# A change to a kernel

A Trainium2 kernel in raw Bass. Each change is traced through the code before it is run; then its result is given, and at the end why.

## The inputs

From the reference program:

~~~python
D_MODEL = 1024
BATCH = 1
SEQ = 2048
DEPTH = 1
HEAD_DIM = 64
MIX_WIDTH = D_MODEL
RWKV_WIDTH = MIX_WIDTH // 2
ATTN_WIDTH = MIX_WIDTH - RWKV_WIDTH
RWKV_HEADS = RWKV_WIDTH // HEAD_DIM
ATTN_Q_HEADS = ATTN_WIDTH // HEAD_DIM
ATTN_KV_HEADS = 2
ATTN_GROUP = ATTN_Q_HEADS // ATTN_KV_HEADS
DECAY_LORA = 64
ICLR_LORA = 64
GATE_LORA = 128
N_DIRS = 2
WINDOW = 128
BLOCK = 128
REL_BUCKETS = 32
REL_MAX_DIST = 128
D_FF = ((8 * D_MODEL // 3 + 127) // 128) * 128
CONV_WIDTH = 3
NORM_EPS = 1e-6
LNX_EPS = 64e-5
RWKV_SPLITS = [RWKV_WIDTH, 2 * RWKV_WIDTH, 3 * RWKV_WIDTH,
               3 * RWKV_WIDTH + DECAY_LORA, 3 * RWKV_WIDTH + DECAY_LORA + ICLR_LORA]
RWKV_COLS = 3 * RWKV_WIDTH + DECAY_LORA + ICLR_LORA + GATE_LORA
KV_COLS = ATTN_KV_HEADS * HEAD_DIM
ATTN_COLS = ATTN_WIDTH + 2 * KV_COLS
N_IN = RWKV_COLS + ATTN_COLS
kernel_name = "hybrid_rwkv7_swa_convglu_encoder"
_drawn_inputs = setup_inputs
def setup_inputs(seed: int = 0) -> dict:
    key = jax.random.key(seed)
    ks = jax.random.split(key, 26)
    L, C = DEPTH, RWKV_WIDTH
    nrm = lambda k, shape, s: jax.random.normal(k, shape, jnp.float32) * s
    return {
        "x": nrm(ks[0], (BATCH, SEQ, D_MODEL), 1.0),
        "g_mix": 1.0 + nrm(ks[1], (L, D_MODEL), 0.02),
        "w_in": nrm(ks[2], (L, D_MODEL, N_IN), D_MODEL ** -0.5),
        "mu_prev": jax.random.uniform(ks[3], (L, RWKV_COLS), jnp.float32, 0.0, 0.5),
        "mu_next": jax.random.uniform(ks[4], (L, RWKV_COLS), jnp.float32, 0.0, 0.5),
        "w0": jax.random.uniform(ks[5], (L, N_DIRS, C), jnp.float32, -6.5, -1.0),
        "w2": nrm(ks[6], (L, N_DIRS, DECAY_LORA, C), 0.1),
        "a0": nrm(ks[7], (L, N_DIRS, C), 0.3),
        "a2": nrm(ks[8], (L, N_DIRS, ICLR_LORA, C), 0.5 * ICLR_LORA ** -0.5),
        "g2": nrm(ks[9], (L, GATE_LORA, C), GATE_LORA ** -0.5),
        "k_k": 0.85 + nrm(ks[10], (L, C), 0.05),
        "k_a": 1.0 + nrm(ks[11], (L, C), 0.05),
        "r_k": nrm(ks[12], (L, RWKV_HEADS, HEAD_DIM), 0.1),
        "lnx_w": 1.0 + nrm(ks[13], (L, C), 0.02),
        "lnx_b": nrm(ks[14], (L, C), 0.01),
        "q_gain": 1.0 + nrm(ks[15], (L, HEAD_DIM), 0.02),
        "k_gain": 1.0 + nrm(ks[16], (L, HEAD_DIM), 0.02),
        "rel_bias": nrm(ks[17], (REL_BUCKETS, ATTN_Q_HEADS), 0.3),
        "sink": nrm(ks[18], (L, ATTN_Q_HEADS), 0.5),
        "w_out": nrm(ks[19], (L, MIX_WIDTH, D_MODEL), MIX_WIDTH ** -0.5),
        "g_ffn": 1.0 + nrm(ks[20], (L, D_MODEL), 0.02),
        "w_up": nrm(ks[21], (L, D_MODEL, 2 * D_FF), D_MODEL ** -0.5),
        "conv_w": nrm(ks[22], (L, CONV_WIDTH, 2 * D_FF), CONV_WIDTH ** -0.5),
        "conv_b": nrm(ks[23], (L, 2 * D_FF), 0.01),
        "w_down": nrm(ks[24], (L, D_FF, D_MODEL), D_FF ** -0.5),
    }
def setup_inputs(seed=0):
    import zlib
    import numpy as np
    out = dict(_drawn_inputs(seed))
    spreads = {}
    factors = {'g_mix': 3.504,
     'w2': 4.276,
     'lnx_w': 28.062,
     'lnx_b': 60.821,
     'q_gain': 8.0,
     'k_gain': 8.0,
     'rel_bias': 7.87,
     'sink': 8.0,
     'g_ffn': 12.647,
     'conv_b': 24.917}
    for name, (base, spread) in spreads.items():
        noise = np.random.default_rng([zlib.crc32(name.encode()), seed]).standard_normal(out[name].shape)
        drawn = base * np.exp(spread * noise) if base else spread * noise
        out[name] = __import__('jax').numpy.asarray(drawn.astype(out[name].dtype))
    for name, factor in factors.items():
        out[name] = (out[name] * factor).astype(out[name].dtype)
    return out
~~~

## The kernel

This version passes the check below. Parts that the changes do not touch are left out, as marked.

~~~python
from contextlib import ExitStack
import numpy as np
import concourse.bass as bass
from concourse import mybir
ALU = mybir.AluOpType
ACT = mybir.ActivationFunctionType
AX_X = mybir.AxisListType.X
F32 = mybir.dt.float32
F32R = mybir.dt.float32r
P = 128
T = 2048
DM = 1024
KD = DM // P
NT = 512
TN = T // NT
HD = 64
# ... lines 17 to 19 left out
AH = 8
# ... lines 21 to 28 left out
CONST_COLS = dict(ident=128, heads_ones=128, all_ones=128)
# ... lines 30 to 36 left out
def host_constants():
# ... lines 38 to 42 left out
    parts = dict(
        ident=p == q, heads_ones=same, all_ones=np.ones((128, 128)),
# ... lines 45 to 58 left out
def semaphores(nc, ctx, phase, names):
    return {n: ctx.enter_context(nc.semaphore(f"{phase}_{n}")) for n in names}
# ... lines 61 to 69 left out
def load_bias(K, sp, loaded):
    rows = K.bias_rows
    for a in range(P // STEP):
        src = bass.AP(rows.tensor, P - 1 + a * (512 - STEP), [[511, STEP], [BIAS_COPIES * 512, AH], [1, 3 * P]])
        sp.dma_start(K.bias[a * STEP:(a + 1) * STEP], src).then_inc(loaded, 16)
def load_q(K, sp, b, loaded):
    half = AH // 2
    for j in range(2):
        rows = slice(HD * j, HD * j + HD)
        sp.dma_start(K.q[rows, b % 2, half * j:half * j + half],
                     K.q_dram[rows, :, b * P:(b + 1) * P]).then_inc(loaded, 16)
def first_block(nc, K):
# ... lines 82 to 87 left out
    with ExitStack() as ctx:
        sb = lambda n, s, t=F32: ctx.enter_context(nc.sbuf_tensor("first_" + n, s, t))
        ps = lambda n, s: ctx.enter_context(nc.psum_tensor("first_" + n, s, F32))
        S = semaphores(nc, ctx, "first", [
            "const_in", "rb_in", "ones_set", "bias_row", "bias_copied", "bias_out", "gained"]
            + [f"x_in{k}" for k in range(KD)] + ["q_saved0", "q_saved1", "q_in", "bias_in"]
            + ["x_squared", "x_summed", "x_rooted", "x_inverted", "scaled", "high", "low",
               "w_in0", "w_in1", "w_hi", "w_lo", "projected", "copied", "squared", "summed", "rooted", "inverted", "normed",
# ... lines 96 to 108 left out
        p_proj = ps("p_proj", [P, 2, NT])
        p_heads = ps("p_heads", [P, 2, NT])
        p_v = ps("p_v", [P, 2, NT])
        p_ss = ps("p_ss", [P, NT])
        p_row = ps("p_row", [P, NT])
        early = K.v_tok.rearrange("p b t -> p (b t)")
        onehot, outside, row = early[0:32, 0:512], early[0:1, 512:1024], early[0:AH, 1024:1536]
        toks = lambda n: slice(n * NT, (n + 1) * NT)
        is_qk = lambda g: g >= 0 and g % MT < QK
        qk_count = lambda g: g // MT * QK + min(g % MT, QK)
        def done(eng, name, n):
            if n > 0:
                eng.wait_ge(S[name], n)
# ... lines 122 to 124 left out
        with nc.Block() as block:
# ... lines 126 to 169 left out
            def _(pe):
# ... lines 171 to 182 left out
                def turn_v(g):
                    n = g // MT
                    done(pe, "copied", g + 1)
                    done(pe, "v_copied", n - 1)
                    for t in range(NT // P):
                        mm = pe.transpose(p_v[:, n % 2, t * P:(t + 1) * P], raw[:, g % 2, t * P:(t + 1) * P],
                                          K.const("ident"))
                    mm.then_inc(S["turned"], 1)
                def body(g, n, m):
                    done(pe, "w_lo", g + 1)
                    done(pe, "copied", g - 1)
                    if is_qk(g - 2):
                        done(pe, "squared", qk_count(g - 2) + 1)
                    for k in range(KD):
                        if m == 0:
                            done(pe, "low", n * KD + k + 1)
                        mm = product(pe, p_proj[:, g % 2], w_hi[:, g % 2, k], w_lo[:, g % 2, k],
                                     K.h_hi[:, k, toks(n)], K.h_lo[:, k, toks(n)], k == 0, k == KD - 1)
                    mm.then_inc(S["projected"], 1)
# ... lines 202 to 215 left out
            def _(act):
# ... lines 217 to 231 left out
                def split(g):
                    done(act, f"w_in{g % 2}", 16 * (g // 2 + 1))
                    done(act, "projected", g - 1)
                    nc.scalar.copy(w_hi[:, g % 2], w[:, g % 2]).then_inc(S["w_hi"], 1)
                def head_root(g):
# ... lines 237 to 239 left out
                    nc.scalar.activation(head_inv[:, g % 2], p_heads[:, g % 2], ACT.Sqrt, scale=1.0 / HD,
                                         bias=K.vec("eps")).then_inc(S["rooted"], 1)
                def copy_v(g):
# ... lines 243 to 246 left out
                    nc.scalar.copy(K.v_tok[:, n * (NT // P):(n + 1) * (NT // P)].rearrange("p a d -> p (a d)"),
                                   p_v[:, n % 2]).then_inc(S["v_copied"], 1)
                def take(g):
# ... lines 250 to 257 left out
                    nc.scalar.copy(raw[:, g % 2], p_proj[:, g % 2]).then_inc(S["copied"], 1)
# ... lines 259 to 284 left out
                tt = nc.gpsimd.tensor_tensor
                def scale(n, ks):
                    for k in ks:
                        done(pool, "x_inverted", n + 1)
                        tt(xt[:, k], xt[:, k], inv[:, :], ALU.mult).then_inc(S["scaled"], 1)
                def split(g):
                    done(pool, "w_hi", g + 1)
                    tt(w_lo[:, g % 2], w[:, g % 2], w_hi[:, g % 2].bitcast(F32), ALU.subtract).then_inc(
                        S["w_lo"], 1)
                split(0)
                scale(0, range(KD))
                def body(g, n, m):
                    if g + 1 < ITEMS:
                        split(g + 1)
                    if n + 1 < TN and m >= 3:
                        scale(n + 1, SCALE[m])
                slots(pool, body)
            @block.vector
            def _(dve):
                def invert(n):
                    done(dve, "x_rooted", n + 1)
                    nc.vector.reciprocal(inv[:, :], inv[:, :]).then_inc(S["x_inverted"], 1)
                def low(n, ks):
                    for k in ks:
                        done(dve, "high", n * KD + k + 1)
                        nc.vector.scalar_tensor_tensor(
                            out=K.h_lo[:, k, toks(n)], in0=xt[:, k], scalar=K.vec("g_mix", k),
                            in1=K.h_hi[:, k, toks(n)].bitcast(F32), op0=ALU.mult,
                            op1=ALU.subtract).then_inc(S["low"], 1)
                def normed(g):
                    n, m, i = g // MT, g % MT, qk_count(g)
                    done(dve, "rooted", i + 1)
                    nc.vector.reciprocal(head_inv[:, g % 2], head_inv[:, g % 2]).then_inc(S["inverted"], 1)
                    done(dve, "inverted", i + 1)
                    done(dve, "copied", g + 1)
                    to = K.k_t[:, toks(n)] if m == QK - 1 else raw[:, g % 2]
                    gain = K.vec("k_gain") if m == QK - 1 else q_gain[:, :]
                    nc.vector.scalar_tensor_tensor(out=to, in0=raw[:, g % 2], scalar=gain, in1=head_inv[:, g % 2],
                                                   op0=ALU.mult, op1=ALU.mult).then_inc(S["normed"], 1)
                nc.vector.memset(one_row[:, :], 1.0).then_inc(S["ones_set"], 1)
                dve.wait_ge(S["const_in"], 32)
                nc.vector.tensor_scalar(q_gain[:, :], K.vec("q_gain"), -HD ** -0.5, None, ALU.mult).then_inc(
                    S["gained"], 1)
                dve.wait_ge(S["gained"], 1)
                invert(0)
                dve.wait_ge(S["bias_row"], 1)
                nc.vector.tensor_scalar(row, p_row[0:AH, :], -1.0, None, ALU.mult).then_inc(S["bias_copied"], 1)
                low(0, range(KD))
                def body(g, n, m):
                    if n + 1 < TN and m == 3:
                        invert(n + 1)
                    if n + 1 < TN and m >= 4:
                        low(n + 1, HIGH[m])
                    if g >= 1 and is_qk(g - 1):
                        normed(g - 1)
                slots(dve, body)
        end_phase(nc, S)
def end_phase(nc, sems):
    nc.clear_and_free_semaphores(list(sems.values()))
    nc.all_engine_barrier()
def attention_block(nc, K):
    HH = AH // 2
    HW = HH // 2
    W = 3 * P
    ITEMS = NB * AH
    PB = 2 * HH
    GROUPS = ITEMS // HH
    SCALE, TURN, WEIGH = 5, 7, 9
    with ExitStack() as ctx:
        sb = lambda n, s: ctx.enter_context(nc.sbuf_tensor("attention_" + n, s, F32))
        ps = lambda n, s: ctx.enter_context(nc.psum_tensor("attention_" + n, s, F32))
        S = semaphores(nc, ctx, "attention", [
            "q_in0", "q_in1", "w_in", "w_hi", "w_lo", "sink_set", "end_sink", "scored", "biased", "exped", "inverted",
            "scaled_pool", "scaled_dve", "turned", "copied_even", "copied_odd", "weighed", "out_copied",
            "out_saved0", "out_saved1"])
        bias, q = K.bias, K.q
        s_sb = sb("s", [P, AH, W + 1])
        prob = sb("prob", [P, PB, W + 1])
        prob_t = sb("prob_t", [P, 2, 3, HH, P])
        least, den, inv = (sb(n, [P, 2, AH]) for n in ("least", "den", "inv"))
# ... lines 365 to 376 stand in the diff
            return (P if b == 0 else 0, 2 * P if b == NB - 1 else W)
        def done(eng, name, n):
            if n > 0:
                eng.wait_ge(S[name], n)
        def copied(eng, i):
            if i >= 0:
                done(eng, "copied_odd" if i % 2 else "copied_even", i // 2 + 1)
        def scaled(eng, i):
            if i % HH == HH - 1:
                done(eng, "scaled_dve", i // HH + 1)
            else:
                done(eng, "scaled_pool", i // HH * (HH - 1) + i % HH + 1)
        def slots(eng, *stages):
            last = max(lag for lag, _ in stages)
            for i in range(ITEMS + last):
                for lag, stage in stages:
                    if 0 <= i - lag < ITEMS:
                        stage(*items[i - lag])
        with nc.Block() as block:
            @block.sync
            def _(sp):
                def load(b):
                    done(sp, "scored", (b - 1) * AH)
                    load_q(K, sp, b, S[f"q_in{b % 2}"])
                for b in range(NB):
                    if b + 2 < NB:
                        load(b + 2)
                    if b == NB - 1:
                        done(sp, "biased", ITEMS)
                        sp.dma_start(K.rwkv_w[:, :, :], K.d["w_rwkv"][0]).then_inc(S["w_in"], 16)
                    for s in range(2):
                        sp.wait_ge(S["out_copied"], 2 * b + s + 1)
                        for odd in range(2):
                            for j in range(2):
                                to = K.attn_out[rows(odd), 2 * j + s, b * P:(b + 1) * P]
                                sp.dma_start(to, o_t[rows(j), b % 2, HW * s + odd]).then_inc(
                                    S[f"out_saved{b % 2}"], 16)
                for j in range(2):
                    sp.wait_ge(S[f"out_saved{j}"], 128 * (NB // 2))
            @block.tensor
            def _(pe):
                def score(i, b, h):
                    if i % 2:
                        return
                    lo, hi = window(b)
                    if h == 0:
                        done(pe, f"q_in{b % 2}", 32 * (b // 2))
                    done(pe, "biased", i - 1)
                    for i, b, h in items[i:i + 2]:
                        pe.matmul(p_s[:, i % 3, lo:hi], q[rows(i % 2), b % 2, h],
                                  K.k_t[rows(i % 2), b * P - P + lo:b * P - P + hi], start=True,
                                  stop=True).then_inc(S["scored"], 1)
# ... lines 429 to 438 stand in the diff
                    if not last_of_group(i):
                        return
                    copied(pe, i - 1)
                    copied(pe, i)
                    g = i // HH
# ... lines 444 to 450 stand in the diff
                slots(pe, (0, score), (TURN, turn), (WEIGH, weigh))
            def copy_turned(eng, copy, i, b, name):
# ... lines 453 to 460 stand in the diff
                ops.tensor_scalar(prob[:, i % PB, lo:hi], prob[:, i % PB, lo:hi], inv[:, b % 2, h:h + 1], None,
                                  ALU.mult).then_inc(S[name], 1)
            @block.scalar
            def _(act):
                done(act, "sink_set", 1)
                def exp(i, b, h):
                    lo, hi = window(b)
                    done(act, "biased", i + 1)
                    done(act, "turned", i - PB + 1)
                    done(act, "inverted", i // HH - 3)
                    if b == NB - 1:
                        done(act, "end_sink", i % AH + 1)
                    nc.scalar.activation(prob[:, i % PB, lo:hi + 1], s_sb[:, h, lo:hi + 1], ACT.Exp, scale=-1.0,
                                         bias=least[:, b % 2, h:h + 1],
                                         accum_out=den[:, b % 2, h:h + 1]).then_inc(S["exped"], 1)
                def copy(i, b, h):
                    if i % 2 == 0:
                        copy_turned(act, nc.scalar.copy, i, b, "copied_even")
                def copy_out(i, b, h):
                    if last_of_group(i):
# ... lines 481 to 487 stand in the diff
                        nc.scalar.copy(K.rwkv_hi[:, :, :], K.rwkv_w[:, :, :]).then_inc(S["w_hi"], 1)
                slots(act, (1, exp), (TURN + 1, copy), (WEIGH, split), (WEIGH + 1, copy_out))
            @block.gpsimd
            def _(pool):
                def scale(i, b, h):
                    if not last_of_group(i):
                        scale_rows(pool, nc.gpsimd, i, b, h, "scaled_pool")
                slots(pool, (SCALE, scale))
            @block.vector
            def _(dve):
                nc.vector.tensor_scalar(nsink[:, :], K.vec("sink"), -1.0, None, ALU.mult)
                nc.vector.tensor_scalar(s_sb[:, :, W], K.vec("sink"), -1.0, None, ALU.mult).then_inc(
                    S["sink_set"], 1)
                dve.wait_ge(S["sink_set"], 1)
                def score(i, b, h):
                    lo, hi = window(b)
                    done(dve, "scored", i + 1)
                    done(dve, "exped", i - AH + 1)
                    if b == NB - 1:
                        nc.vector.tensor_copy(s_sb[:, h, hi:hi + 1], nsink[:, h:h + 1]).then_inc(
                            S["end_sink"], 1)
                    nc.vector.tensor_tensor_reduce(
                        s_sb[:, h, lo:hi], p_s[:, i % 3, lo:hi], bias[:, h, lo:hi], 1.0, nsink[:, h:h + 1],
                        ALU.add, ALU.min, least[:, b % 2, h:h + 1]).then_inc(S["biased"], 1)
                def invert(i, b, h):
                    if last_of_group(i):
                        first = i // HH % 2 * HW
                        halves = lambda x: x[:, b % 2].rearrange("p (j h) -> p j h", j=2)[:, :, first:first + HW]
                        done(dve, "exped", i + 1)
                        if b >= 2:
                            scaled(dve, i - 2 * AH - 1)
                            scaled(dve, i - 2 * AH)
                        nc.vector.reciprocal(halves(inv), halves(den)).then_inc(
                            S["inverted"], 1)
                def copy(i, b, h):
                    if i % 2:
                        copy_turned(dve, nc.vector.tensor_copy, i, b, "copied_odd")
                def scale(i, b, h):
                    if last_of_group(i):
                        scale_rows(dve, nc.vector, i, b, h, "scaled_dve")
                def split(i, b, h):
                    if i == ITEMS - 1:
                        done(dve, "w_hi", 1)
                        nc.vector.tensor_tensor(K.rwkv_lo[:, :, :], K.rwkv_w[:, :, :], K.rwkv_hi[:, :, :].bitcast(F32),
                                                ALU.subtract).then_inc(S["w_lo"], 1)
                slots(dve, (0, score), (2, invert), (SCALE - 2, scale), (TURN + 1, copy), (WEIGH, split))
        end_phase(nc, S)
def rwkv_project_block(nc, K):
    RKV = 3 * RU
    with ExitStack() as ctx:
        sb = lambda n, s, t=F32: ctx.enter_context(nc.sbuf_tensor("rwkv_project_" + n, s, t))
        S = semaphores(nc, ctx, "rwkv_project", ["padded", "keep_a", "keep_set", "w_in", "w_hi", "w_lo"]
                       + [f"{n}{b}" for b in range(2)
                          for n in ("projected", "copied", "mixed0", "mixed1", "mixed2", "stored")]
                       + ["lora_copied", "lora_in", "w0_in"])
        w_hi = [K.rwkv_hi, sb("w_hi1", [P, KD, P], F32R)]
        w_lo = [K.rwkv_lo, sb("w_lo1", [P, KD, P], F32R)]
        mix = [sb("mix0", [P, T])]
        sb("ahead", [P, 3 * KD * P])
        w = K.rwkv_w
        mix.append(sb("mix1", [P, T]))
        raw = sb("raw_pad", [P, 2, T + 2])
        keep = sb("keep", [P, R_TILES])
        p_proj = ctx.enter_context(nc.psum_tensor("p_rwkv", [P, 2, TN, NT], F32))
        w_dram = K.d["w_rwkv"].rearrange("m p k c -> p m (k c)")
        store = K.rkv.rearrange("c p m t -> p m c t")
        mu_p, mu_n = K.vec("mu_prev"), K.vec("mu_next")
        with nc.Block() as block:
            @block.sync
            def _(sp):
                def load(m):
                    sp.dma_start(w[:, :, :].rearrange("p k c -> p (k c)"),
                                 w_dram[:, bass.ds(m, 1), :]).then_inc(S["w_in"], 16)
                sp.sem_inc(S["w_in"], 16)
                load(1)
                sp.wait_ge(S["lora_in"], 16)
                for d in range(2):
                    first = K.vec_at["w0"][0] + d * RU
                    for u in range(RU):
                        sp.dma_start(K.lora[64:65, d, u * P:(u + 1) * P],
                                     K.d["vecs"][:, first + u:first + u + 1].rearrange("p o -> o p"),
# ... lines 569 to 589 left out
            def _(pe):
                def tile(g, b, first, last):
                    pe.wait_ge(S["w_lo"], g * 2 + b + 1)
                    for n in range(TN):
                        if not first:
                            pe.wait_ge(S[f"copied{b}"], (g - 1) * TN + n + 1)
                        toks = slice(n * NT, (n + 1) * NT)
                        for k in range(KD):
                            mm = product(pe, p_proj[:, b, n], w_hi[b][:, k], w_lo[b][:, k],
                                         K.h_hi[:, k, toks], K.h_lo[:, k, toks], k == 0, k == KD - 1)
                        mm.then_inc(S[f"projected{b}"], 1)
                pairs(pe, tile)
            @block.scalar
            def _(act):
                def split(m, b):
                    act.wait_ge(S["w_in"], m * 16 + 16)
                    nc.scalar.copy(w_hi[b][:, :, :], w[:, :, :]).then_inc(S["w_hi"], 1)
# ... lines 607 to 609 left out
                def tile(g, b, first, last):
                    if b == 0:
                        if not first:
# ... lines 613 to 617 left out
                    for n in range(TN):
                        act.wait_ge(S[f"projected{b}"], g * TN + n + 1)
                        if n == 0 and not first:
                            act.wait_ge(S[f"mixed2{b}"], g)
                        nc.scalar.copy(raw[:, b, 1 + n * NT:1 + (n + 1) * NT],
                                       p_proj[:, b, n]).then_inc(S[f"copied{b}"], 1)
                        if last and b == 1 and n == 1:
                            act.wait_ge(S["mixed20"], R_TILES // 2)
                            nc.scalar.activation(K.xw[0:64, :], mix[0][0:64], ACT.Tanh).then_inc(S["lora_copied"], 1)
                            nc.scalar.copy(K.xw[64:128, :], mix[0][64:128]).then_inc(S["lora_copied"], 1)
                pairs(act, tile)
            @block.vector
            def _(dve):
# ... lines 631 to 641 left out
                def tile(g, b, first, last):
# ... lines 643 to 645 left out
                    if last and b:
                        mixed(g, b, m, K.xg, slice(0, T - NT - 1), TN - 1, 1)
                        mixed(g, b, m, K.xg, slice(T - NT - 1, T), TN, 2)
                    else:
                        mixed(g, b, m, mix[b][:, :], slice(0, T), TN, 1, not first)
                def mixed(g, b, m, to, at, quarters, nth, reused=False):
                    here, left, right = (slice(at.start + j, at.stop + j) for j in (1, 0, 2))
                    dve.wait_ge(S[f"copied{b}"], g * TN + quarters)
# ... lines 654 to 668 left out
GATE = {n: slice(RU * j, RU * j + RU) for j, n in enumerate(GATES)}
def gates_block(nc, K):
# ... lines 671 to 678 left out
    with ExitStack() as ctx:
        sb = lambda n, s: ctx.enter_context(nc.sbuf_tensor("gates_" + n, s, F32))
        ps = lambda n, s: ctx.enter_context(nc.psum_tensor("gates_" + n, s, F32))
        S = semaphores(nc, ctx, "gates", [
            "tok_lora", "iclr_lora", "ss", "csum", "sig", "iclr", "sq", "log", "inv", "row", "kk", "b1",
            "ones", "less", "csum_out", "keep", "kd", "kn", "w_in", "k_in0", "k_in1", "saved0", "saved1"])
# ... lines 685 to 695 left out
        p_tok = ps("p_tok", [P, 2, RW])
        p_iclr = ps("p_iclr", [P, 2, NT])
        p_csum = ps("p_csum", [P, 2, RU, P])
        p_ss = ps("p_ss", [P, 2, NT])
# ... lines 700 to 702 left out
        def done(eng, name, n):
            if n > 0:
                eng.wait_ge(S[name], n)
# ... lines 706 to 708 left out
        with nc.Block() as block:
            @block.sync
            def _(sp):
# ... lines 712 to 719 left out
                for n in range(TN):
                    def save(first, last):
                        at = slice(group(first) * L, (group(last) + RU) * L)
                        sp.dma_start(dst[:, n * CN:(n + 1) * CN, at],
                                     out[:, n % 2, :, group(first):group(last) + RU].rearrange(
# ... lines 725 to 758 left out
            def _(pe):
# ... lines 760 to 765 left out
                def running(g, n, i, d, t):
                    done(pe, "sig", g + 1)
                    done(pe, "csum_out", g - 1)
                    for u in range(RU):
                        mm = pe.matmul(p_csum[:, g % 2, u], sig[:, g % 2, u * P:(u + 1) * P], tri[:, d],
                                       start=True, stop=True)
                    mm.then_inc(S["csum"], 1)
# ... lines 773 to 838 left out
            def _(dve):
# ... lines 840 to 842 left out
                def copy_row(n):
                    at = slice(n * NT, (n + 1) * NT)
# ... lines 845 to 881 left out
def recurrence_block(nc, K):
# ... lines 883 to 892 left out
    with ExitStack() as ctx:
        def sb(n, *s):
            return [ctx.enter_context(nc.sbuf_tensor(f"rec_{n}{d}", [P, *s], F32)) for d in range(2)]
        def one(n, *s):
            return ctx.enter_context(nc.sbuf_tensor("rec_" + n, [P, *s], F32))
        S = {}
# ... lines 899 to 928 left out
        W = one("W", BL, BL)
# ... lines 930 to 936 left out
        bank = [[ctx.enter_context(nc.psum_tensor(f"rec_bank{j}{d}", [P, RU, P], F32)) for j in range(4)]
                for d in range(2)]
# ... lines 939 to 946 left out
        problems = lambda c, d: slice((c % GROUP * 2 + d) * RU, (c % GROUP * 2 + d) * RU + RU)
        HALVES = [slice(0, 64), slice(64, 128)]
        DIRS = range(2)
        def done(eng, name, d, n):
            if n > 0:
                eng.wait_ge(S[name][d], n)
# ... lines 953 to 957 left out
        def solve(eng, ops, g, i):
# ... lines 959 to 967 left out
            for b in range(BL - 1):
                if not before < share[b] <= PARTS[i] + 1e-9:
                    continue
                below, cols, n = slice(b + 1, BL), slice(0, b + 1), BL - 1 - b
# ... lines 972 to 980 left out
        with nc.Block() as block:
            @block.sync
            def _(sp):
# ... lines 984 to 1013 left out
                def first_quarter():
                    chunks = slice(0, NCH // TN)
# ... lines 1016 to 1054 left out
            def _(pe):
                ident = K.const("ident")
                def pair(to, lhs, rhs, start=True, stop=True):
                    for rows in HALVES:
                        mm = pe.matmul(to[rows], lhs[rows], rhs[rows], start=start, stop=stop)
                    return mm
                def each(to, lhs, rhs):
                    for u in range(RU):
                        mm = pair(to[:, u], lhs[:, u], rhs[:, u])
                    return mm
                def turned(to, x):
                    for u in range(RU):
                        for rows in HALVES:
                            mm = pe.matmul(to[rows, u], x[rows, u], ident[rows, rows], start=True, stop=True)
                    return mm
                def x_part(c, d):
# ... lines 1071 to 1075 left out
                    for u in range(RU):
                        if c > 0:
                            pair(to[:, u], ar[d][:, c % RING, u, 0:L], H[d][:, c % 2, u], True, False)
                        mm = pair(to[:, u], akrk[d][:, c % 2, u, 0:L], vtok[d][:, c % 2, u], c == 0, True)
                    mm.then_inc(S["x"][d], 1)
# ... lines 1081 to 1084 left out
                def h_part(c, d):
# ... lines 1086 to 1088 left out
                    for u in range(RU):
                        pair(to[:, u], toks[d][:, u, 1], vtok[d][:, c % 2, u], True, False)
                        mm = pair(to[:, u], toks[d][:, u, 0], us[d][:, u], False, True)
                    mm.then_inc(S["h"][d], 1)
                def y_part(c, d):
# ... lines 1094 to 1097 left out
                    for u in range(RU):
# ... lines 1099 to 1101 left out
                        mm = pair(to[:, u], us[d][:, u], rb[d][:, c % 2, u], False, True)
                    mm.then_inc(S["y"][d], 1)
# ... lines 1104 to 1160 left out
            def _(act):
                copy = nc.scalar.copy
# ... lines 1163 to 1165 left out
                def x_copy(c, d):
                    done(act, "x", d, c + 1)
                    copy(xs[d][:, :, :], bank[d][0][:, :, 0:L]).then_inc(S["x_copied"][d], 1)
                def u_copy(c, d):
                    done(act, "u", d, c + 1)
                    done(act, "y", d, c)
                    copy(us[d][:, :, :], bank[d][0][:, :, 0:L]).then_inc(S["u_copied"][d], 1)
# ... lines 1173 to 1181 left out
                def tok_copy(c, d):
                    done(act, "tok", d, c + 1)
                    done(act, "h", d, c)
                    copy(toks[d][:, :, :, :], bank[d][3].rearrange("p u (j t) -> p u j t", j=2)).then_inc(
# ... lines 1186 to 1196 left out
                def y_copy(c, d):
                    done(act, "y", d, c + 1)
                    done(act, parity("y", c), d, 16 * (c // 2))
                    copy(ys[d][:, c % 2], bank[d][1][:, :, 0:L]).then_inc(S["y_copied"][d], 1)
                def v_copy(r, d):
                    done(act, "v", d, r + 1)
                    done(act, parity("kept", r), d, 16 * (r // 2))
                    copy(vtok[d][:, r % 2], bank[d][3 - r % 2 * 3][:, :, 0:L]).then_inc(S["v_copied"][d], 1)
# ... lines 1205 to 1208 left out
                def cross_copy(m, d):
                    done(act, "cross", d, m + 1)
                    done(act, "corner", d, m)
                    copy(low[d][:, :, 0:BL], bank[d][1][:, :, 0:BL]).then_inc(S["m_copied"][d], 1)
                def gram_copy(f, d):
                    done(act, "diag_b", d, f + 1)
                    done(act, "cross", d, f - RING + 1)
                    copy(ring_g[d][:, f % RING, :, BL:L], bank[d][2][:, :, BL:L]).then_inc(S["g_copied"][d], 1)
# ... lines 1217 to 1250 left out
            def _(dve):
# ... lines 1252 to 1322 left out
                def merge(m, d):
                    done(dve, "corner", d, m + 1)
                    right = slice(BL, L) if d == 0 else slice(0, BL)
# ... lines 1326 to 1353 left out
def mix_block(nc, K):
    CN = NT // L
    EARLY = 6
    LATE = 2
    SLOTS = TN * KD
    with ExitStack() as ctx:
        sb = lambda n, s, t=F32: ctx.enter_context(nc.sbuf_tensor("mix_" + n, s, t))
        ps = lambda n, s: ctx.enter_context(nc.psum_tensor("mix_" + n, s, F32))
        S = semaphores(nc, ctx, "mix", [
            "g2_in", "w_in0", "w_in1", "w_hi", "w_lo", "y_in", "k_in", "v_in", "a_in", "x_in0", "x_in1", "x_in2",
            "saved0", "saved1", "saved2", "both", "key0", "mean", "centred", "squared", "key1",
            "square_mean", "dot", "gate", "log", "inv", "norm0", "bonus", "with_bonus", "gated", "hi", "lo",
# ... lines 1366 to 1371 left out
        hi = sb("hi", [P, KD, NT], F32R)
        lo = sb("lo", [P, KD, NT], F32R)
# ... lines 1374 to 1381 left out
        p_out = ps("p_out", [P, 3, NT])
        p_mean, p_var, p_dot, p_gate, p_total = (ps(n, [P, NT]) for n in (
# ... lines 1384 to 1388 left out
        first = lambda n: -EARLY if n == 0 else (n - 1) * KD + LATE
        item_at = {first(n) + u: (n * RU + u, n, u) for n in range(TN) for u in range(RU)}
        toks = lambda n: slice(n * NT, (n + 1) * NT)
# ... lines 1392 to 1402 left out
        def done(eng, name, n):
            if n > 0:
                eng.wait_ge(S[name], n)
# ... lines 1406 to 1410 left out
        with nc.Block() as block:
            @block.sync
            def _(sp):
# ... lines 1414 to 1416 left out
                def load_quarter(n):
                    at = slice(n * CN, (n + 1) * CN)
                    rkv = K.rkv.rearrange("c p m t -> p c (m t)")
                    gat = K.gates.rearrange("c p m t -> p c (m t)")
                    done(sp, "lo", n * KD)
# ... lines 1422 to 1453 left out
                for s in range(SLOTS):
# ... lines 1455 to 1457 left out
                    if s == AHEAD:
                        done(sp, "lo", TN * KD)
# ... lines 1460 to 1479 left out
            def _(pe):
# ... lines 1481 to 1500 left out
                def project(s):
# ... lines 1502 to 1505 left out
                    for i, k in enumerate(ORDER):
                        if m == 0:
                            done(pe, "lo", n * KD + i + 1)
                        mm = product(pe, p_out[:, s % 3], w_hi[:, m, k], w_lo[:, m, k], hi[:, k], lo[:, k],
                                     i == 0, i == KD - 1)
                        if m == KD - 1:
                            mm.then_inc(S["used"], 1)
                        elif i == KD - 1:
                            mm.then_inc(S["summed"], 1)
# ... lines 1515 to 1526 left out
                def up_ahead(half):
                    done(pe, "up_w_lo", half + 1)
                    for k in range(KD):
                        mm = product(pe, K.up_p[:, half, 0], K.up_hi[:, half, k], K.up_lo[half][:, k],
                                     K.h0_hi[:, k], K.h0_lo[:, k], k == 0, k == KD - 1)
                    mm.then_inc(S["ahead"], 1)
# ... lines 1533 to 1540 left out
            def _(act):
                act.preload_act_table_set("natural_log_exp_and_others")
                def split_w(m):
                    done(act, f"w_in{m % 2}", 16 * (m // 2 + 1))
                    nc.scalar.copy(w_hi[:, m], w[:, m % 2]).then_inc(S["w_hi"], 1)
                def high(n):
                    for i, k in enumerate(ORDER):
                        if n >= 1:
                            done(act, "used", (n - 1) * KD + i + 1)
                        if k >= RU:
                            done(act, "a_in", 16 * (n + 1))
                            op = nc.scalar.copy(hi[:, k], attn[:, k - RU])
                        else:
                            done(act, "gated", n * RU + k + 1)
                            op = nc.scalar.copy(by_chunk(hi[:, k]), y[:, 0, :, k])
                        op.then_inc(S["hi"], 1)
# ... lines 1557 to 1561 left out
                def root(g, n, u):
                    done(act, "square_mean", g + 1)
                    nc.scalar.activation(sq[:, g % 2], p_var[:, :], ACT.Ln, scale=1.0 / HD,
# ... lines 1565 to 1575 left out
                for s in slots:
# ... lines 1577 to 1590 left out
                    for half in weight_ahead(s, 0):
                        done(act, "up_w_in", 16)
                        nc.scalar.copy(K.up_hi[:, half], K.up_w[:, half]).then_inc(S["up_w_hi"], 1)
# ... lines 1594 to 1636 left out
            def _(dve):
# ... lines 1638 to 1642 left out
                def low(n):
                    for i, k in enumerate(ORDER):
                        done(dve, "hi", n * KD + i + 1)
                        if k >= RU:
                            op = tt(lo[:, k], attn[:, k - RU], hi[:, k].bitcast(F32), ALU.subtract)
                        else:
                            op = tt(by_chunk(lo[:, k]), y[:, 0, :, k], by_chunk(hi[:, k].bitcast(F32)),
                                    ALU.subtract)
                        op.then_inc(S["lo"], 1)
                def centre(g, n, u):
                    done(dve, "mean", g + 1)
                    stt(out=y[:, 0, :, u], in0=by_chunk(p_mean[:, :]), scalar=-1.0 / HD, in1=y[:, 0, :, u],
# ... lines 1655 to 1720 left out
def up_block(nc, K):
    with ExitStack() as ctx:
# ... lines 1723 to 1726 left out
        S = semaphores(nc, ctx, "up", by_dve + by_act + by_pe + [
            "w_in", "w_hi", "w_lo", "padded", "saved", "x_in0", "x_in1", "x_scaled", "h_hi", "h_lo"])
# ... lines 1729 to 1735 left out
        toks = lambda n: slice(n * NT, (n + 1) * NT)
# ... lines 1737 to 1740 left out
        EARLY, LATE = slice(0, T - NT - 1), slice(T - NT - 1, T)
        def pairs(eng, first, body):
            first()
# ... lines 1744 to 1746 left out
        with nc.Block() as block:
            @block.sync
            def _(sp):
# ... lines 1750 to 1760 left out
                def store(j, last):
                    at = EARLY if last else slice(0, T)
# ... lines 1763 to 1765 left out
                def first():
# ... lines 1767 to 1781 left out
                pairs(sp, first, body)
                sp.wait_ge(S["saved"], 16 * FT + 32)
            @block.tensor
            def _(pe):
                prime(pe, [S[n] for n in by_pe])
                prime(pe, [S[n] for n in by_pe])
                def quarter(half, n):
                    for k in range(KD):
                        x_hi, x_lo = h_at(n, k)
                        mm = product(pe, p_u[:, half, n], w_hi[:, half, k], w_lo[half][:, k],
                                     x_hi, x_lo, k == 0, k == KD - 1)
                    mm.then_inc(S["proj_" + "gv"[half]], 1)
                def first():
# ... lines 1795 to 1806 left out
                pairs(pe, first, body)
# ... lines 1808 to 1817 left out
            def _(act):
# ... lines 1819 to 1823 left out
                def split(item, half):
                    act.wait_ge(S["w_in"], item * 16 + 16)
                    nc.scalar.copy(w_hi[:, half], w[:, :, :]).then_inc(S["w_hi"], 1)
# ... lines 1827 to 1831 left out
                def take(half, j, n):
                    c = "gv"[half]
                    act.wait_ge(S["proj_" + c], j * TN + n + 2)
                    nc.scalar.copy(raw[:, half, 1 + n * NT:1 + (n + 1) * NT],
# ... lines 1836 to 1840 left out
                def first():
# ... lines 1842 to 1864 left out
                pairs(act, first, body)
            @block.vector
            def _(dve):
# ... lines 1868 to 1881 left out
                def taps(half, j, at=slice(0, T), quarters=TN, nth=1):
                    c = "gv"[half]
                    here, left, right = (slice(at.start + i, at.stop + i) for i in (1, 0, 2))
# ... lines 1885 to 1901 left out
                def product_out(j, at=slice(0, T), nth=1):
# ... lines 1903 to 1905 left out
                def first():
# ... lines 1907 to 1927 left out
                pairs(dve, first, body)
        end_phase(nc, S | K.rows_in)
def down_block(nc, K):
    SLOTS = FT // 2
    with ExitStack() as ctx:
        sb = lambda n, s, t=F32: ctx.enter_context(nc.sbuf_tensor("down_" + n, s, t))
        S = semaphores(nc, ctx, "down", [f"w_in{k}" for k in range(FT)] + [f"act_in{k}" for k in range(SLOTS)]
                       + ["x_in", "w_hi", "w_lo", "act_hi", "act_lo", "summed", "added", "saved"])
# ... lines 1936 to 1951 left out
        with nc.Block() as block:
            @block.sync
            def _(sp):
                sp.sem_inc(S["saved"], 16)
                def load_act(first, k):
                    sp.dma_start(at[:, k % SLOTS], act_dram[:, k, bass.ds(first, NT)]).then_inc(
# ... lines 1958 to 1985 left out
            def _(pe):
                def body(n, last):
                    for k in range(FT):
# ... lines 1989 to 1991 left out
                        for m in range(KD):
                            if k == 0:
                                pe.wait_ge(S["added"], n * KD + m + 1)
                            cols = slice(m * P, (m + 1) * P)
# ... lines 1996 to 1999 left out
            def _(act):
                act.sem_inc(S["summed"], 2 * KD)
                def split(n, k):
                    act.wait_ge(S["summed"], (n * FT + k + 1) * KD)
                    act.wait_ge(S[f"w_in{k}"], 16)
                    nc.scalar.copy(w_hi[:, k % 2], w[:, k]).then_inc(S["w_hi"], 1)
                    act.wait_ge(S[f"act_in{k % SLOTS}"], n * 32 + 16 * (k // SLOTS) + 16)
                    nc.scalar.copy(at_hi[:, k % 2], at[:, k % SLOTS]).then_inc(S["act_hi"], 1)
# ... lines 2008 to 2041 left out
def build(nc, d, out):
    K = Kit()
    K.nc = nc
    K.d = d
    K.out = out
    cat, ncst = columns_at(CONST_COLS)
    vat, nvec = columns_at(VECS)
    K.vec_at = vat
    K.bias_rows = nc.dram_tensor("bias_rows", [AH, BIAS_COPIES, 512], F32, kind=d["_scratch"]).ap()
    K.rkv = nc.dram_tensor("rkv_chunks", [NCH, P, 3 * RU, L], F32, kind=d["_scratch"]).ap()
    K.gates = nc.dram_tensor("gate_chunks", [NCH, P, len(GATES) * RU, L], F32, kind=d["_scratch"]).ap()
    K.q_dram = nc.dram_tensor("q_dram", [P, AH // 2, T], F32, kind=d["_scratch"]).ap()
    K.v_chunks = nc.dram_tensor("v_chunks", [NCH, P, RU * L], F32, kind=d["_scratch"]).ap()
    K.attn_out = nc.dram_tensor("attn_out", [P, RU, T], F32, kind=d["_scratch"]).ap()
    K.y_dirs = nc.dram_tensor("y_dirs", [2, NCH, P, RU * L], F32, kind=d["_scratch"]).ap()
    K.x2_dram = nc.dram_tensor("x2_dram", [KD, P, T], F32, kind=d["_scratch"]).ap()
    K.act_out = nc.dram_tensor("act_out", [FT, P, T], F32, kind=d["_scratch"]).ap()
    with ExitStack() as ctx:
        sb = lambda n, s: ctx.enter_context(nc.sbuf_tensor(n, s, F32))
        K.consts = sb("consts_sb", [P, ncst])
        K.vecs = sb("vecs_sb", [P, nvec])
        K.const = lambda n: K.consts[:, cat[n][0]:cat[n][1]]
        K.vec = lambda n, i=None: (K.vecs[:, vat[n][0]:vat[n][1]] if i is None
                                   else K.vecs[:, vat[n][0] + i:vat[n][0] + i + 1])
        phases(nc, K)
def phases(nc, K):
# ... lines 2068 to 2071 left out
    with hold("h_hi", wide, F32R) as K.h_hi, hold("h_lo", wide, F32R) as K.h_lo:
        with hold("k_t", [P, T]) as K.k_t, hold("v_tok", [P, NB, P]) as K.v_tok:
# ... lines 2074 to 2081 left out
        K.xg = right.enter_context(hold("xg", [P, T], F32, "right"))
        K.xw = small.enter_context(hold("xw", [P, T], F32, "right"))
        K.lora = small.enter_context(hold("lora", [P, 4, RW], F32, "right"))
# ... lines 2085 to 2087 left out
    K.rv = shared.enter_context(hold("rv", [P, 2, T // TN // L, RU, L], F32, "right"))
    K.inp = shared.enter_context(hold("rec_inp", [P, 2, 2, 5 * RU, L], F32, "right"))
    shared.close()
    K.h0_hi = right.enter_context(hold("h0_hi", [P, KD, NT], F32R, "right"))
    K.h0_lo = right.enter_context(hold("h0_lo", [P, KD, NT], F32R, "right"))
    K.up_lo = [right.enter_context(hold("up_w_lo0", [P, KD, P], F32R, "right"))]
    recurrence_block(nc, K)
    K.up_lo.append(right.enter_context(hold("up_w_lo1", [P, KD, P], F32R, "right")))
    K.inv_all = right.enter_context(hold("inv_all", [P, T], F32, "right"))
# ... lines 2097 to 2101 left out
    K.rows_in = semaphores(nc, right, "rows", ["in0", "in1"])
# ... lines 2103 to 2107 left out
def kernel(**inputs):
# ... lines 2109 to 2141 left out
    laid = dict(
# ... lines 2143 to 2145 left out
        w_attn=tiles(w_in, _np.concatenate([qk_cols, rcols + 640 + _np.arange(128)])), w_rwkv=tiles(w_in, slice(0, rcols)),
        rel_bias=g["rel_bias"], lora=lora, g2=g["g2"][0],
        w_out=tiles(g["w_out"][0], slice(None)),
        w_up=_np.stack([tiles(w_up[:, :FT * 128], slice(None)), tiles(w_up[:, FT * 128:], slice(None))],
# ... lines 2150 to 2161 left out
~~~

## The check

Each version is built for the chip and then run in the instruction-level simulator with its race detector on. The run must end, and the outputs must be finite and agree with the reference within bounds. A version can fail by a data race, a semaphore race, a deadlock, NaN or inf, wrong values, a read of memory that it has not written, or a refusal by the build. The simulator fills memory that was never written with NaN and refuses most reads of bytes that still belong to an earlier tile.

## Change 1, to the kernel above

~~~diff
--- before.py
+++ after.py
@@ -365,12 +365,14 @@
         nsink = sb("nsink", [P, AH])
         o_t = sb("o_t", [P, 2, HH, P])
         p_s = ps("p_s", [P, 3, NT])
-        p_t = ps("p_t", [P, 3, NT])
-        p_o = ps("p_o", [P, 2, HH, P])
+        p_t = ps("p_t", [P, 2, 2, NT])
+        p_o = ps("p_o", [P, 2, HW, P])
         ident = K.const("ident")
         items = [(i, i // AH, i % AH // 2 + i % 2 * HH) for i in range(ITEMS)]
         def rows(j):
             return slice(HD * j, HD * j + HD)
+        def turned_at(i):
+            return p_t[:, i // 2 % 2, :, i % 2 * 3 * HD:(i % 2 + 1) * 3 * HD].rearrange("p j (c q) -> p c j q", q=HD)
         def last_of_group(i):
             return i % HH == HH - 1
         def window(b):
@@ -429,10 +431,11 @@
                 def turn(i, b, h):
                     lo, hi = window(b)
                     scaled(pe, i)
-                    copied(pe, i - 3)
+                    copied(pe, i - 4)
                     for c in range(lo // P, hi // P):
-                        mm = pe.transpose(p_t[:, i % 3, c * P:(c + 1) * P],
-                                          prob[:, i % PB, c * P:(c + 1) * P], ident)
+                        for j in range(2):
+                            mm = pe.matmul(turned_at(i)[:, c, j], prob[rows(j), i % PB, c * P:(c + 1) * P],
+                                           ident[rows(j), rows(j)], start=True, stop=True)
                     mm.then_inc(S["turned"], 1)
                 def weigh(i, b, h):
                     lo, hi = window(b)
@@ -444,7 +447,7 @@
                     done(pe, "out_copied", g - 1)
                     for c in range(lo // P, hi // P):
                         for j in range(2):
-                            mm = pe.matmul(p_o[rows(j), g % 2, 0:HW], K.v_tok[:, b - 1 + c, rows(j)],
+                            mm = pe.matmul(p_o[rows(j), g % 2], K.v_tok[:, b - 1 + c, rows(j)],
                                            prob_t[:, g % 2, c, HW * j:HW * j + HW],
                                            start=(c == lo // P), stop=(c == hi // P - 1))
                     mm.then_inc(S["weighed"], 1)
@@ -453,8 +456,9 @@
                 lo, hi = window(b)
                 done(eng, "turned", i + 1)
                 done(eng, "weighed", i // HH - 1)
-                copy(prob_t[:, i // HH % 2, lo // P:hi // P, i % 2 * HW + i % HH // 2],
-                     p_t[:, i % 3, lo:hi].rearrange("p (c q) -> p c q", q=P)).then_inc(S[name], 1)
+                blocks = slice(lo // P, hi // P)
+                copy(prob_t[:, i // HH % 2, blocks, i % 2 * HW + i % HH // 2].rearrange("p c (j q) -> p c j q", q=HD),
+                     turned_at(i)[:, blocks]).then_inc(S[name], 1)
             def scale_rows(eng, ops, i, b, h, name):
                 lo, hi = window(b)
                 done(eng, "inverted", i // HH + 1)
@@ -481,7 +485,7 @@
                         g, first = i // HH, i // HH % 2 * HW
                         done(act, "weighed", g + 1)
                         done(act, f"out_saved{b % 2}", 128 * (b // 2))
-                        nc.scalar.copy(o_t[:, b % 2, first:first + HW], p_o[:, g % 2, 0:HW]).then_inc(S["out_copied"], 1)
+                        nc.scalar.copy(o_t[:, b % 2, first:first + HW], p_o[:, g % 2]).then_inc(S["out_copied"], 1)
                 def split(i, b, h):
                     if i == ITEMS - 1:
                         done(act, "w_in", 16)
~~~

### Trace

1. Hunks, in order.
 - Hunk 1: `p_t` goes from `[P, 3, NT]` to `[P, 2, 2, NT]`. `p_o` goes from `[P, 2, HH, P]` to `[P, 2, HW, P]`. `turned_at(i)` is new.
 - Hunk 2: `turn` waits `copied(pe, i - 4)` in place of `i - 3`. It issues two 64-row matmuls per key block in place of one transpose.
 - Hunk 3: `weigh` writes `p_o[rows(j), g % 2]`.
 - Hunk 4: `copy_turned` reads `turned_at(i)[:, blocks]` and writes `prob_t` through a `c (j q)` view.
 - Hunk 5: `copy_out` reads `p_o[:, g % 2]`.
 - Semaphore names and increment counts are unchanged.

2. PSUM space. `NT` is 512 fp32, one 2 KiB bank. `p_s` takes 3 banks, `p_t` takes 2*2 = 4, and `p_o` takes 2*2*128 = 512 fp32 = 1. The sum is 8 of 8 banks, so it fits exactly.

3. Values of the new turn. The stationary operand is `prob[rows(j), i % PB, c*P:(c+1)*P]`, K = 64 and M = 128. The moving operand is `ident[rows(j), rows(j)]`, K = 64 and N = 64. The product is `out[key, q] = prob[64j+q, key]`, shape [128, 64], which matches `turned_at(i)[:, c, j]`. The copy puts it at column j*64+q of `prob_t`, which is the old layout. Both operands start at partition 0 or 64, in step. The values agree.

4. Bounds of `turned_at`. Columns are `i % 2 * 192` to `+192`, so i even uses 0..191 and i odd uses 192..383, inside each bank. Index j picks the bank. Each matmul writes 64 columns and never crosses a bank. At b = 0 the written blocks are c = 1, 2 and the copy reads 1:3. At b = 15 both use 0:2. No unwritten byte is read. Operands have at most four dimensions.

5. Row tiles. j = 0 and j = 1 are different row tiles and go to different banks. The Trainium skill's PSUM page forbids two row tiles in one bank × quadrant at once; j chooses the bank here, so that is kept. The increment sits on the last matmul, and matmuls complete in program order per the TensorE page, so `turned` covers all of them.

6. Does `start=True` damage a neighbour's data? It clears bits over the bank, not data. Each turn matmul is a complete group of one. In `weigh`, the c loop for group g finishes before group g+1 begins on the same queue, and j = 0 and j = 1 lie in different quadrants. No partial sum is lost.

7. `p_o` in one bank: can PE write group g while ACT reads group g-1? `done(pe, "out_copied", g - 1)` covers only group g-2. However, `weigh` also waits `copied(pe, i - 1)` with i = 4g+3, that is item 4g+2, copied by ACT at slot (4g+2)+8 = 4g+10. ACT's `copy_out` of group g-1 has i = 4g-1 and slot 4g-1+10 = 4g+9, earlier in the strictly FIFO ACT queue. For g = 1: copy_out(0) at slot 13, copy(6) at slot 14, and PE waits for `copied_even` 4. For g = 31: copy_out(30) at 133, copy(126) at 134. In the other direction, `done(act, "weighed", g + 1)` holds copy_out(g), and weigh(g+1) waits for copy(4g+6), behind copy_out(g). The shared bank is ordered.

8. Byte reuse in `p_t`. Item i has the bytes of item i-4 (pair `i // 2 % 2`, half `i % 2`). `copied(pe, i - 4)` names that item: i = 4 waits `copied_even` 1, i = 5 waits `copied_odd` 1, i = 127 waits for item 123, `copied_odd` 62. Byte reuse is closed.

9. Bank use in `p_t`. Items 0 and 1 both sit in pair 0, banks j = 0 and j = 1, at columns 0..191 and 192..383. Is PE's turn(1) kept apart from ACT's copy(0)?
 - PE turn(0), then `turned` becomes 1. ACT copy(0) waits `turned` >= 1 and reads both banks of pair 0.
 - PE turn(1) waits only `scaled(pe, 1)` and `copied(-3)`, which is nothing. It writes both banks of pair 0.
 - `scaled` of item 1 is `scaled_pool` 2, from Pool, held by `inverted`, which comes from `exped`. ACT's exps for group 0 lie at slots 1 to 4, before copy(0) at slot 8, so they say nothing about copy(0).
 Nothing orders the write after the read. In the other order, copy(0) waits for `turned` 1 and not 2. The two are unordered and touch the same bank over all quadrants.

10. Middle trip, i = 64 and 65, pair 0. ACT copy(64) waits `turned` 65. PE turn(65) waits `scaled_pool` for 65 and item 61's copy by DVE. Neither mentions copy(64). Again they are unordered. The last pair, 126 and 127, behaves alike: turn(127) waits `scaled_dve` 32 and copy(123).

11. Second pairing. turn(4) waits for copy(0) on ACT, while item 1, copied by DVE, lives in the same banks. `copied(pe, i - 4)` for i = 4 does not require copy(1), and weigh(0), which waits for items 2 and 3, is at PE slot 12 after turn(4) at slot 11. PE may write while DVE reads.

12. Third pairing. ACT copy(0) waits `turned` 1 and DVE copy(1) waits `turned` 2. No wait joins them, so two engines may read one bank together. The PSUM page counts reads against reads as `PSUM_COLLISION`, and disjoint columns do not help.

13. Comparison with the old layout: `p_t[:, i % 3]` gave each item its own bank and `copied(i - 3)` freed that whole bank, so neither pairing existed. `prob` reuse stays held by `turned` at i-7, and `prob_t` reuse by `weighed`; both are undisturbed.

14. Weighing. Values, bounds, space, the shared `p_o` bank and semaphore counts hold. The fault is in `p_t`: even and odd items share banks while their writer and two readers are ordered only by item. It arises from the first pair and recurs for all 64 pairs, with PE naturally going on to the odd item while ACT copies the even one. The expected first failure is an unordered same-bank access. The remaining doubt is whether the detector judges by bank or only by bytes, since the bytes themselves are disjoint and ordered.

Verdict before the run: it fails with a data race (chance of passing: 33 in 100).

### Result

The version failed with a data race.

~~~text
PsumBankConflict: PSUM bank conflict (core 0): Activation READ(attention_p_t) and the earlier PE WRITE(attention_p_t) both use PSUM bank 3, partitions 0-31, and nothing orders them: the earlier instruction is PE instruction #663 and engine Activation is only synchronized with PE instructions through #658.
Prior Instruction I-2029 :  PE Matmult out=[dt.float32@attention_p_t_set+320:[[2048, 128], [1, 64]]] in=[dt.float32@consts_sb_set:[[384, 64], [1, 64]], dt.float32@attention_prob_set+641:[[3080, 64], [1, 128]]] start_tensor_calc=True stop_tensor_calc=True tile_size=(64, 128) tile_position=(0, 0) 
Current Instruction I-3498 : ACT TensorCopy wait:S[attention_turned]>=1 out=[dt.float32@attention_prob_t_set+512:[[3072, 128], [512, 2], [1, 128]]] in=[dt.float32@attention_p_t_set+64:[[2048, 128], [64, 2], [512, 2], [1, 64]]]  update:S[attention_copied_even]++1
~~~

## Trying a fix

Step 9 found this: PE #663 writes item 1's block c = 2, j = 0 at `attention_p_t` +320 in bank 3, while Activation's copy of item 0, waiting for `attention_turned` >= 1, is synchronized only through #658. Steps 11 and 12 need the reader engines separated too, hence banks by parity.

~~~diff
--- before.py
+++ after.py
@@ -373,5 +373,5 @@
             return slice(HD * j, HD * j + HD)
         def turned_at(i):
-            return p_t[:, i // 2 % 2, :, i % 2 * 3 * HD:(i % 2 + 1) * 3 * HD].rearrange("p j (c q) -> p c j q", q=HD)
+            return p_t[:, i % 2, :, i // 2 % 2 * 3 * HD:(i // 2 % 2 + 1) * 3 * HD].rearrange("p j (c q) -> p c j q", q=HD)
         def last_of_group(i):
             return i % HH == HH - 1
@@ -432,5 +432,5 @@
                     lo, hi = window(b)
                     scaled(pe, i)
-                    copied(pe, i - 4)
+                    copied(pe, i - 2)
                     for c in range(lo // P, hi // P):
                         for j in range(2):
~~~

Even items keep two banks read only by ACT, odd items two read only by DVE. `turn(i)` waits for the copy of item i - 2, the banks' last reader, and the copy of i waits for `turned` i + 1. Space stays at eight banks and j still separates row tiles. The shorter lookahead risks deadlock, but PE reaches `turn(i)` at slot i + 7 and the copy lies at slot i + 6. The remaining doubt is the shared `p_o` bank, ordered only through ACT's queue. Chance of passing: 88 in 100.

The patched version passed the check.

The run bears out that banks by parity with `copied(pe, i - 2)` pass the check. Neither line was tested alone, and the patched version was not run on a chip. It cures the fault. It gives up lookahead: `turn(i)` now waits for item i - 2, where the change waited for i - 4, so the alternating column halves protect nothing more. No further place needs mending; the shared `p_o` bank passed with its lines untouched.

## Why change 1 failed

The deciding rule is in the message and the Trainium skill's PSUM page: accesses of two engines to one bank and quadrant must be ordered, whatever bytes they touch. Before the change, one bank per item and a wait for that bank's previous item kept it. On a chip the page gives `PSUM_COLLISION` with mostly wrong reads when the accesses coincide, so harm is possible there; chip: not run.

The trace in hindsight. Step 9 decided it, naming the very pair in the message.

The result settles step 14's doubt: the detector judges by bank and quadrant, not only by bytes.

Steps 11 and 12 named two further pairings, PE `turn(4)` against DVE `copy(1)`, and ACT against DVE reads. The recount leaves both unordered in the failing code: `turn(4)` needs `inverted` 2, which DVE issues in slot 9 just before `copy(1)`. No message shows either. The patched version has neither, because items of different parity use different banks and `copied(pe, i - 2)` covers equal parity.

Step 7's ordering of the shared `p_o` bank recounts correctly. The first message does not test it, but the patched version keeps that bank and its waits and passed.

To carry over. When a change packs tiles of several items into one PSUM bank, check that the waits order any two accesses by different engines to one bank and quadrant, including the next item's write and the other engine's read, even where the columns are disjoint.
